# A change to a kernel

A Trainium2 kernel in raw Bass. Each change is traced through the code before it is run; then its result is given, and at the end why.

## The inputs

From the reference program:

~~~python
D_MODEL = 1024
BATCH = 1
SEQ = 1024
DEPTH = 2
A_HEADS = 8
A_HEAD_DIM = 64
A_WIDTH = A_HEADS * A_HEAD_DIM
DILATED_PATTERNS = ((128, 1), (512, 4), (2048, 16))
A_HALF_STEPS = 64
A_BLOCK = 64
REL_BUCKETS = 32
REL_MAX_DISTANCE = 1024
B_HEADS = 4
B_KEY_DIM = 128
B_VAL_DIM = 256
B_K_WIDTH = B_HEADS * B_KEY_DIM
B_V_WIDTH = B_HEADS * B_VAL_DIM
B_GATE_RANK = 16
B_GATE_NORMALIZER = 16.0
C_HEADS = 12
C_HEAD_DIM = 128
C_WIDTH = C_HEADS * C_HEAD_DIM
MIX_WIDTH = A_WIDTH + B_V_WIDTH
AB_IN_WIDTH = 3 * A_WIDTH + 2 * B_K_WIDTH + B_V_WIDTH + 2 * B_GATE_RANK + MIX_WIDTH
C_IN_WIDTH = 5 * C_WIDTH
CHUNK = 32
N_EVEN = (DEPTH + 1) // 2
N_ODD = DEPTH // 2
NORM_EPS = 1e-5
DEEPNORM_ALPHA = (2 * DEPTH) ** 0.25
DEEPNORM_BETA = (8 * DEPTH) ** -0.25
DEPTH_2 = 1
GRID_W = 64
CTX_LEN = 256
CHUNK_2 = 64
CONV_W = 5
POOL_WINDOWS = (2, 4, 8, 16)
POOL_DIM = D_MODEL // 4
POOL_GROUP = POOL_DIM // len(POOL_WINDOWS)
SSD_DIM = 3 * D_MODEL // 8
SSD_HEAD_DIM = 64
EPS = 1e-6
def setup_inputs(seed=0):
    out = dict(first_inputs(seed))
    for name, value in second_inputs(seed + 1).items():
        if name != "x":
            out[name + "_2"] = value
    return out
def setup_inputs(seed=0):
    import zlib
    import numpy as np
    out = dict(_drawn_inputs(seed))
    spreads = {}
    factors = {'gla_gate_up': 2.981,
     'gla_gate_bias': 6.769,
     'gla_norm': 8.0,
     'hgrn_lower_bounds': 8.0,
     'hgrn_norm': 8.0,
     'rel_bias': 8.0,
     'ctx_2': 5.227,
     'c_ctx_2': 7.363,
     'norm1_g_2': 3.071,
     'norm2_g_2': 5.32,
     'pool_scale_2': 6.87,
     'ssd_conv_b_2': 8.0,
     'ssd_d_2': 200.0,
     'ssd_norm_g_2': 5.53,
     'gdn_norm_g_2': 8.0}
    for name, (base, spread) in spreads.items():
        noise = np.random.default_rng([zlib.crc32(name.encode()), seed]).standard_normal(out[name].shape)
        drawn = base * np.exp(spread * noise) if base else spread * noise
        out[name] = __import__('jax').numpy.asarray(drawn.astype(out[name].dtype))
    for name, factor in factors.items():
        out[name] = (out[name] * factor).astype(out[name].dtype)
    return out
~~~

## The kernel

This version passes the check below. Parts that the changes do not touch are left out, as marked.

~~~python
from contextlib import ExitStack
import numpy as np
import concourse.bass as bass
from concourse import mybir
F32 = mybir.dt.float32
I32 = mybir.dt.int32
U32 = mybir.dt.uint32
ALU = mybir.AluOpType
ACT = mybir.ActivationFunctionType
AX_X = mybir.AxisListType.X
P = 128
D = 1024
KB = D // P
SEQ = 1024
BANK = 512
def wait(eng, sem, value):
    if not isinstance(value, int) or value > 0:
        eng.wait_ge(sem, value)
# ... lines 19 to 34 left out
def prologue(nc, tag, src, dst, rel_bias, buckets, vectors, vpad, c, c_ctx, sT, weights, ring, low_w, low_at):
    T = SEQ // P
    with ExitStack() as ctx:
        sb = lambda n, s, d=F32: ctx.enter_context(nc.sbuf_tensor(f"{tag}_{n}", s, d))
        sem = own_semaphores(nc, ctx, tag)
        raw = sb("raw", [P, T, D])
        ident = sb("ident", [P, P])
# ... lines 42 to 49 left out
        bias_loaded, zeroed, made, scaled, stored = sem("bias_loaded"), sem("zeroed"), sem("made"), sem("scaled"), sem("stored")
# ... lines 51 to 138 left out
    u, f, before = 0, 0, 0
# ... lines 140 to 154 left out
def project(nc, tag, jobs, loaded=None):
    W = max(j.width for j in jobs)
    with ExitStack() as ctx:
        sb = lambda n, s, d=F32: ctx.enter_context(nc.sbuf_tensor(f"{tag}_{n}", s, d))
        sem = own_semaphores(nc, ctx, tag)
# ... lines 160 to 238 left out
    def __init__(self, sb, sem, pbank, jobs, slots, ring, banks, stages, lead=0, ready=()):
# ... lines 240 to 361 left out
SNAP1, PLAIN, SNAP21, SNAP22, JOIN22, JOIN21, LAST = range(7)
# ... lines 363 to 373 left out
    def __init__(self, sem, xT, xs, ring, wsum, stage, ps, units, slots, held, lead=0):
# ... lines 375 to 431 left out
        sp.wait_ge(self.added if i in self.BY_DVE else self.moved, self.nth[f])
# ... lines 433 to 508 left out
def project_halves(nc, tag, xT, xs, ring, wsum, stage, units, ahead, low_w, low_out):
    HK = KB // 2
    with ExitStack() as ctx:
        sem = own_semaphores(nc, ctx, tag)
        low = ctx.enter_context(nc.sbuf_tensor(f"{tag}_low", [2 * RANK, 2, BANK], F32))
        ps = [ctx.enter_context(nc.psum_tensor(f"{tag}_ps{b}", [P, BANK], F32)) for b in range(6)]
        ps_l = [ctx.enter_context(nc.psum_tensor(f"{tag}_ps_l{b}", [P, BANK], F32)) for b in range(2)]
# ... lines 516 to 564 left out
CH = 32
NCH = SEQ // CH
FWD, BWD = 0, 1
TILES = SEQ // P
# ... lines 569 to 592 left out
    rows = w.rearrange("(k p) n -> p k n", p=P)
# ... lines 594 to 596 left out
def projected_scan(nc, tag, heads, xT, w, ring, bounds, out, gate_out, spill, q_scale):
# ... lines 598 to 601 left out
    C = heads * P
# ... lines 603 to 607 left out
    STEPS = heads * TILES
    SNAP1, PLAIN, SNAP21, SNAP22, JOIN22, JOIN21, LAST = range(7)
# ... lines 610 to 710 left out
    with ExitStack() as ctx:
        sb = lambda n, s, d=F32: ctx.enter_context(nc.sbuf_tensor(f"{tag}_{n}", s, d))
        sem = own_semaphores(nc, ctx, tag)
        pbank = lambda n: ctx.enter_context(nc.psum_tensor(f"{tag}_{n}", [P, BANK], F32))
# ... lines 715 to 737 left out
        ident = sb("ident", [P, P])
# ... lines 739 to 1189 left out
        def _(act):
            def take(f):
# ... lines 1192 to 1218 left out
                elif i == LAST:
                    act.wait_ge(added, added_at[f - LAST + JOIN21])
# ... lines 1221 to 1235 left out
            def move_keys(h, p):
                act.wait_ge(turned, carried(h, p) + 1)
                wait(act, upd_done, carried(h, max(0, p - 1)))
                act.activation(k_tok[:, p % 2, :, :], ps_a[(TILES * h + p) % 2][:, 0:2 * P].rearrange("p (d c) -> p d c", d=2), ACT.Copy).then_inc(ktok_done, 1)
            def move_out(g):
                act.wait_ge(out_done, g + 1)
                wait(act, stored[g % 2], 32 * (g // 2))
                act.activation(o_stage[:, g % 2, :, :], ps_a[g % 2][:, 2 * P:4 * P].rearrange("p (d c) -> p d c", d=2), ACT.Copy).then_inc(out_moved, 1)
# ... lines 1244 to 1281 left out
def close_layer(nc, tag, x, x_next, xT_next, o, gate, gain, w_out, ln_gain, ln_bias, V, alpha, ahead, attn=None, attn_heads=0):
# ... lines 1283 to 1285 left out
    W = A + WO
    NB = W // P
# ... lines 1288 to 1292 left out
    with ExitStack() as ctx:
        sb = lambda n, s, d=F32: ctx.enter_context(nc.sbuf_tensor(f"{tag}_{n}", s, d))
        sem = own_semaphores(nc, ctx, tag)
        pbank = lambda n: ctx.enter_context(nc.psum_tensor(f"{tag}_{n}", [P, BANK], F32))
# ... lines 1297 to 1299 left out
        ident = sb("ident", [P, P])
        of, ob = sb("of", [P, 2, WO]), sb("ob", [P, WO])
        gt = sb("gt", [P, 2, W])
        xt = sb("xt", [P, 2, D])
# ... lines 1304 to 1326 left out
        summed, squared, gated = sem("summed"), sem("squared"), sem("gated")
# ... lines 1328 to 1350 left out
        def _(sp):
# ... lines 1352 to 1360 left out
            def load_x(i, b):
                wait(sp, z_moved, 2 * i + (b - 1))
                sp.dma_start(xt[:, b, :], x[rows(i, b), :]).then_inc(x_loaded[b], 16)
# ... lines 1364 to 1389 left out
        def _(pool):
# ... lines 1391 to 1394 left out
            def front(i, b):
                n = 2 * i + b
                pool.wait_ge(loaded[b], 32 * i + 32)
                pool.tensor_tensor(of[:, b, :], of[:, b, :], ob[:, :], ALU.add).then_inc(summed, 1)
# ... lines 1399 to 1419 left out
        def _(act):
            act.wait_ge(consts, 1)
            def front(i, b):
# ... lines 1423 to 1428 left out
                act.wait_ge(summed, n + 1)
# ... lines 1430 to 1435 left out
            def move_y(i, b):
                n = 2 * i + b
                for g in range(NB // 4):
                    act.wait_ge(y_turned, 3 * n + g + 1)
                    wait(act, z_made, n)
                    act.activation(yT[:, 4 * g:4 * g + 4, :], ps_y[g][:, :].rearrange("p (j c) -> p j c", j=4), ACT.Copy).then_inc(y_moved, 1)
            def move_x(i, b):
                for h in range(2):
                    act.wait_ge(x_turned, 4 * i + 2 * b + h + 1)
                    act.activation(xT_next[:, 4 * h:4 * h + 4, rows(i, b)],
                                   ps_x[h][:, :].rearrange("p (j c) -> p j c", j=4), ACT.Copy).then_inc(x_moved, 1)
# ... lines 1447 to 1612 left out
def dilated_attention(nc, tag, qT, kT, vpad, vectors, attn, xT, xs, ring, wsum, bg_stage, units, sT, ada_w, ada):
# ... lines 1614 to 1620 left out
    with ExitStack() as ctx:
        sb = lambda n, s, d=F32: ctx.enter_context(nc.sbuf_tensor(f"{tag}_{n}", s, d))
        sem = own_semaphores(nc, ctx, tag)
        pbank = lambda n: ctx.enter_context(nc.psum_tensor(f"{tag}_{n}", [P, BANK], F32))
# ... lines 1625 to 1628 left out
        ident = sb("ident", [P, P])
        s_sb = sb("s_sb", [P, 2, 2, 256])
        pT = sb("pT", [P, 2, 2, 2, P])
        shift = sb("shift", [P, 2, 2])
# ... lines 1633 to 1645 left out
        weighted, summed, row_moved = (sem(n) for n in ("weighted", "summed", "row_moved"))
# ... lines 1647 to 1772 left out
        def _(pe):
# ... lines 1774 to 1804 left out
            def total(u):
# ... lines 1806 to 1808 left out
                pe.matmul(ps_a[0:1, 0:n * ADA_W], ones[:, :], acc[:, u % 2, 0:n, :], start=True, stop=True).then_inc(summed, 1)
# ... lines 1810 to 1825 left out
        def _(dve):
            def bias(g):
# ... lines 1828 to 1839 left out
                dve.tensor_scalar(shift[:, s % 2, :], stage[:, s, P:P + 2], -0.125, None, ALU.mult).then_inc(biased, 1)
            def weigh(u, kb, r):
                if kb == 0 and r == 0:
                    dve.wait_ge(ada_loaded[u % 2], 16 * (u // 2 + 1))
                    wait(dve, summed, u - 1)
# ... lines 1845 to 1872 left out
        def _(act):
# ... lines 1874 to 1881 left out
            def move(g):
# ... lines 1883 to 1886 left out
                act.activation(pT[:, s % 2, :, 0:n, :], ps_t[:, :].rearrange("p (h c q) -> p h c q", h=2, q=P)[:, :, 0:n, :], ACT.Copy).then_inc(p_moved, 1)
            def move_row(u):
                n = rows_of(u)
                act.wait_ge(summed, u + 1)
                wait(act, ada_stored, 16 * u)
                act.activation(row[:, 0:n, :], ps_a[0:1, 0:n * ADA_W].rearrange("p (r c) -> p r c", c=ADA_W), ACT.Copy).then_inc(row_moved, 1)
# ... lines 1893 to 1909 left out
def low_rank_scan(nc, tag, heads, V, qT, kT, vals, lowT, up, gate_bias, out, g_scale, q_scale, xT, jobs):
# ... lines 1911 to 1915 left out
    STEPS = heads * TILES
    LEAD = 4
    C = heads * P
    with ExitStack() as ctx:
        sb = lambda n, s, d=F32: ctx.enter_context(nc.sbuf_tensor(f"{tag}_{n}", s, d))
        sem = own_semaphores(nc, ctx, tag)
        pbank = lambda n: ctx.enter_context(nc.psum_tensor(f"{tag}_{n}", [P, BANK], F32))
        low, ups, shift = sb("low", [2 * CH, SEQ]), sb("ups", [2 * CH, C]), sb("shift", [P, 2, heads])
# ... lines 1924 to 1934 left out
        mask, ident, hold = sb("mask", [P, 2, P]), sb("ident", [P, P]), sb("hold", [1, 2])
# ... lines 1936 to 2218 left out
        def _(act):
            def gates(h, half):
# ... lines 2221 to 2223 left out
                for d in range(2):
                    act.activation(z[:, d, half * BANK:(half + 1) * BANK], ps_z[d][:, :], ACT.Identity, bias=shift[:, d, h:h + 1]).then_inc(z_moved, 1)
# ... lines 2226 to 2243 left out
            def move_keys(h, p):
                act.wait_ge(turned, carried(h, p) + 1)
                wait(act, upd_done, carried(h, max(0, p - 1)))
                act.activation(k_tok[:, p % 2, :, :], ps_k[:, 0:2 * P].rearrange("p (d c) -> p d c", d=2), ACT.Copy).then_inc(ktok_done, 1)
            def move_out(g):
                act.wait_ge(out_done, g + 1)
                wait(act, stored[g % 2], 32 * (g // 2))
                act.activation(o_stage[:, g % 2, :, :], ps_o[:, 0:2 * V].rearrange("p (d c) -> p d c", d=2), ACT.Copy).then_inc(out_moved, 1)
            for d in range(2):
                act.dma_start(ups[rank_rows(d), :], up[d]).then_inc(low_loaded, 16)
                with nc.allow_non_contiguous_dma(reason="a bias for each partition"):
                    act.dma_start(shift[:, d, :], gate_bias[d].rearrange("(c p) -> p c", p=P)).then_inc(low_loaded, 16)
# ... lines 2256 to 2287 left out
def close_and_modulate(nc, tag, x, x_next, hT, context, hcT, o, gate, gain, w_out, ln_gain, ln_bias, alpha, norm_g, ada, ada_bias):
    W = o[0].shape[1]
    H, NB = W // P, W // P
    CT = CTX // P
    LEFT = 640
    with ExitStack() as ctx:
        sb = lambda n, s, d=F32: ctx.enter_context(nc.sbuf_tensor(f"{tag}_{n}", s, d))
        sem = own_semaphores(nc, ctx, tag)
        pbank = lambda n: ctx.enter_context(nc.psum_tensor(f"{tag}_{n}", [P, BANK], F32))
# ... lines 2297 to 2300 left out
        ident = sb("ident", [P, P])
        of, ob, gt = (sb(n, [P, 2, W]) for n in ("of", "ob", "gt"))
        xt, y, yT = sb("xt", [P, 2, D]), sb("y", [P, W]), sb("yT", [P, NB, P])
        z, xn, squares = sb("z", [P, D]), sb("xn", [P, 2, D]), sb("squares", [P, D], mybir.dt.bfloat16)
        scaled, out = sb("scaled", [P, D]), sb("out", [P, D])
# ... lines 2306 to 2318 left out
        (summed, squared, gated, var_done, std_done, opened, y_done, y_turned, y_moved, z_made, z_moved,
         lvar_done, lstd_done, centred, x_done, m_std_done, scaled_done, h_done, h_turned, h_moved) = (sem(n) for n in names)
# ... lines 2321 to 2330 left out
        def _(sp):
# ... lines 2332 to 2337 left out
            def load_x(n):
                wait(sp, z_moved, 2 * (n - 1))
                sp.dma_start(xt[:, n % 2, :], x[n * P:(n + 1) * P, :]).then_inc(x_loaded[n % 2], 16)
# ... lines 2341 to 2351 left out
            scale, shift = slice(D, 2 * D), slice(0, D)
# ... lines 2353 to 2372 left out
        def _(pool):
# ... lines 2374 to 2378 left out
            def total(n):
                b = n % 2
                pool.wait_ge(loaded[b], 32 * (n // 2 + 1))
                pool.tensor_tensor(of[:, b, :], of[:, b, :], ob[:, b, :], ALU.add).then_inc(summed, 1)
# ... lines 2383 to 2399 left out
            def shifted(n):
                c = right if n == FINAL else slice(0, D)
                pool.wait_ge(scaled_done, place[False, n] + 1)
                if n:
                    pool.wait_ge(h_turned, 2 * place[False, n - 1] + 2)
                pool.tensor_tensor(out[:, c], scaled[:, c], m_shift[:, 0, c], ALU.add).then_inc(h_done, 1)
            def shifted_context(t):
                pool.wait_ge(scaled_done, place[True, t] + 1)
                pool.tensor_tensor(ctx_rows[t], scaled[:, :], m_shift[:, 1, :], ALU.add).then_inc(h_done, 1)
# ... lines 2409 to 2420 left out
        def _(act):
# ... lines 2422 to 2425 left out
            def head_norms(n):
                act.wait_ge(summed, n)
# ... lines 2428 to 2437 left out
            def move_y(n):
                for g in range(NB // 4):
                    act.wait_ge(y_turned, 3 * n + g + 1)
                    wait(act, z_made, 2 * n)
                    act.activation(yT[:, 4 * g:4 * g + 4, :], ps_y[g][:, :].rearrange("p (j c) -> p j c", j=4), ACT.Copy).then_inc(y_moved, 1)
# ... lines 2443 to 2448 left out
            def move_h(m):
                context_rows, t = order_h[m]
                dst = hcT if context_rows else hT
                for h in range(2):
                    act.wait_ge(h_turned, 2 * m + h + 1)
                    act.activation(dst[:, 4 * h:4 * h + 4, t * P:(t + 1) * P],
                                   ps_h[h][:, :].rearrange("p (j c) -> p j c", j=4), ACT.Copy).then_inc(h_moved, 1)
# ... lines 2456 to 2484 left out
        def _(pe):
# ... lines 2486 to 2494 left out
            def turn_h(m):
                context_rows, t = order_h[m]
                src = ctx_rows[t] if context_rows else out
                pe.wait_ge(h_done, m + 1)
                if (context_rows, t) == (False, FINAL):
                    pe.wait_ge(h_left, 1)
                for h in range(2):
                    wait(pe, h_moved, 2 * m + h - 1)
                    for j in range(4):
                        k = 4 * h + j
                        last = pe.transpose(ps_h[h][:, j * P:(j + 1) * P], src[:, k * P:(k + 1) * P], ident[:, :])
                    last.then_inc(h_turned, 1)
# ... lines 2507 to 2524 left out
        def _(dve):
# ... lines 2526 to 2561 left out
            def scale(m, rows, row):
                dve.wait_ge(m_std_done, m + 1)
                dve.reciprocal(mrstd[:, :], mstd[:, :])
                wait(dve, h_done, m)
# ... lines 2566 to 2591 left out
            def last_shift():
                dve.wait_ge(h_turned, 2 * place[False, FINAL - 1] + 2)
                dve.drain()
                dve.tensor_tensor(out[:, left], scaled[:, left], m_shift[:, 0, left], ALU.add).then_inc(h_left, 1)
# ... lines 2596 to 2619 left out
class Convolution:
    GROUPS = ((0, 4), (4, 8), (8, 10))
# ... lines 2622 to 2625 left out
        self.taps, self.shift = sb("taps", [P, TAPS, NT]), sb("shift", [P, NT])
        self.acc, self.out, self.stage = sb("acc", [P, 2, CONV_W]), sb("out", [P, 2, CONV_W]), sb("stage", [P, 2, T2, P])
        self.ident, self.makes = ident, makes
# ... lines 2629 to 2649 left out
    def load_taps(self, sp):
        with self.nc.allow_non_contiguous_dma(reason="taps and biases for each partition"):
            for j in range(TAPS):
                sp.dma_start(self.taps[:, j, :], self.w[j].rearrange("(n p) -> p n", p=P)).then_inc(self.w_loaded, 16)
            if self.bias is not None:
                sp.dma_start(self.shift[:, :], self.bias.rearrange("(n p) -> p n", p=P)).then_inc(self.w_loaded, 16)
# ... lines 2656 to 2659 left out
        rows = slice(n * P, (n + 1) * P)
# ... lines 2661 to 2687 left out
    def silu(self, act, n):
# ... lines 2689 to 2693 left out
        act.activation(self.out[:, n % 2, m], self.acc[:, n % 2, m], ACT.Silu,
                       bias=self.shift[:, n:n + 1] if self.bias is not None else 0.0).then_inc(self.out_done, 1)
    def move(self, act, n, g):
# ... lines 2697 to 2700 left out
        act.activation(self.stage[:, n % 2, a:b, :], self.bank(n, g)[:, 0:(b - a) * P].rearrange("p (t c) -> p t c", c=P),
                       ACT.Copy).then_inc(self.moved, 1)
# ... lines 2703 to 2725 left out
        self.raw, self.shift, self.rate = sb("dec_raw", [P, T2, N]), sb("dec_shift", [P, N]), sb("dec_rate", [P, N])
# ... lines 2727 to 2729 left out
        both, total = pbank("dec_ps_both"), pbank("dec_ps_total")
# ... lines 2731 to 2793 left out
def project_and_convolve(nc, tag, ident, mask, by_rows, by_columns, context, weights, at, conv_w, tok, first_jobs, jobs, ahead, *tables):
    PARTS = ((HALO, 0, BANK), (HALO + BANK, BANK, BANK), (CTX_AT, None, CTX))
    PER = 2
    with ExitStack() as ctx:
        sb = lambda n, s, d=F32: ctx.enter_context(nc.sbuf_tensor(f"{tag}_{n}", s, d))
        sem = own_semaphores(nc, ctx, tag)
        pbank = lambda n: ctx.enter_context(nc.psum_tensor(f"{tag}_{n}", [P, BANK], F32))
# ... lines 2801 to 2894 left out
        def _(act):
            def take(n, part):
# ... lines 2897 to 2900 left out
                act.activation(conv.u[:, n % 2, at_u:at_u + span], ps[(3 * n + part) % 2][:, 0:span], ACT.Copy).then_inc(u_moved, 1)
# ... lines 2902 to 2952 left out
STEPS = T2
# ... lines 2954 to 2966 left out
    rows = lambda a: a.rearrange("(t p) c -> p t c", p=P)
# ... lines 2968 to 2970 left out
def ssd_scan(nc, tag, mask, inputs, z, dt, cum, from_start, to_end, whole, logs, y_out):
# ... lines 2972 to 2975 left out
    with ExitStack() as ctx:
        sb = lambda n, s, d=F32: ctx.enter_context(nc.sbuf_tensor(f"{tag}_{n}", s, d))
        sem = own_semaphores(nc, ctx, tag)
        pbank = lambda n: ctx.enter_context(nc.psum_tensor(f"{tag}_{n}", [P, BANK], F32))
# ... lines 2980 to 2984 left out
        inter, both = sb("inter", [P, 2, SW]), sb("both", [P, 2, SW])
# ... lines 2986 to 3199 left out
def gdn_prepare(nc, tag, ident, mask, tok, beta, cum, logs, k_n, qT, kT, H, S, beta_rows, diag, attn_out, jobs, ready, ahead):
# ... lines 3201 to 3203 left out
    with ExitStack() as ctx:
        sb = lambda n, s, d=F32: ctx.enter_context(nc.sbuf_tensor(f"{tag}_{n}", s, d))
        sem = own_semaphores(nc, ctx, tag)
        pbank = lambda n: ctx.enter_context(nc.psum_tensor(f"{tag}_{n}", [P, BANK], F32))
        strict, rows = sb("strict", [P, SUB, SUB]), sb("rows", [P, 2, 2, SUB])
# ... lines 3209 to 3220 left out
        (loaded, consts, squared, std_done, normed, turned, t_moved, r_made, kk_made, kq_made,
         arg_done, kk_moved, exp_done, kq_done, h_done, beta_turned, beta_moved, beta_stored, diag_stored, rows_clear, rows_loaded) = (sem(n) for n in names)
# ... lines 3223 to 3229 left out
        def _(sp):
# ... lines 3231 to 3245 left out
            for k, t in enumerate(TILE_ORDER):
# ... lines 3247 to 3251 left out
                sp.wait_ge(h_done, k + 1)
# ... lines 3253 to 3271 left out
        def _(pool):
# ... lines 3273 to 3288 left out
            for k, t in enumerate(TILE_ORDER):
                pool.wait_ge(exp_done, k + 1)
                pool.wait_ge(kk_moved, 2 * k + 2)
                pool.tensor_tensor(H[:, t, :, :], kk[:, k % 2, :, :], dec[:, k % 2, :, :], ALU.mult).then_inc(h_done, 1)
# ... lines 3293 to 3347 left out
        def _(dve):
# ... lines 3349 to 3372 left out
            def args(k, d):
                t = TILE_ORDER[k]
                dve.wait_ge(r_made, 2 * k + 2 - d)
                if d == 1:
                    wait(dve, h_done, k - 1)
# ... lines 3378 to 3420 left out
        def _(act):
            act.wait_ge(beta_turned, 1)
            act.activation(beta_T[0:2 * T2 * GH, :], ps_t[0][0:2 * T2 * GH, 0:P], ACT.Copy).then_inc(beta_moved, 1)
# ... lines 3424 to 3430 left out
            for k, t in enumerate(TILE_ORDER):
                bg.move(act, LEAD + 3 * k)
                for m, dst in enumerate((qT, kT)):
                    act.wait_ge(turned, 2 * k + m + 1)
                    act.activation(dst[:, :, t * P:(t + 1) * P], ps_t[m][:, 0:PAIRS * P].rearrange("p (g i) -> p g i", g=PAIRS),
                                   ACT.Copy).then_inc(t_moved, 1)
                bg.move(act, LEAD + 3 * k + 1)
                act.wait_ge(kk_made, k + 1)
                wait(act, h_done, k - 1)
                for m in range(2):
                    out = kk[:, k % 2, :, :].rearrange("p (g m) i -> p m g i", m=2)[:, m]
                    act.activation(out, ps_t[m][:, 0:PAIRS * P].rearrange("p (g i) -> p g i", g=PAIRS), ACT.Copy).then_inc(kk_moved, 1)
# ... lines 3443 to 3454 left out
def gdn_base(nc, tag, ident, beta, S, diag, lower_rows, upper_rows, jobs, ready, levels):
    MIDDLE = 4
    PARTS = sum(j.units * j.fills for j in jobs)
    with ExitStack() as ctx:
        sb = lambda n, s, d=F32: ctx.enter_context(nc.sbuf_tensor(f"{tag}_{n}", s, d))
        sem = own_semaphores(nc, ctx, tag)
        pbank = lambda n: ctx.enter_context(nc.psum_tensor(f"{tag}_{n}", [P, BANK], F32))
# ... lines 3462 to 3467 left out
        R, L, E, F, M, nb32, nb64 = levels
# ... lines 3469 to 3549 left out
        def _(act):
            def turn(b):
                act.wait_ge(base_done, b + 1)
                act.activation(S_T[:, b, 0, :, :], S[:, b, 0, :, :].rearrange("p j i -> p i j"), ACT.Copy).then_inc(base_turned[0], 1)
# ... lines 3554 to 3558 left out
def gdn_levels(nc, tag, ident, H, lower_rows, upper_rows, inv_out, xbcT, conv_w, conv_b, xbc, bcT, levels):
    with ExitStack() as ctx:
        sb = lambda n, s, d=F32: ctx.enter_context(nc.sbuf_tensor(f"{tag}_{n}", s, d))
        sem = own_semaphores(nc, ctx, tag)
        pbank = lambda n: ctx.enter_context(nc.psum_tensor(f"{tag}_{n}", [P, BANK], F32))
        R, L, E, F, M, nb32, nb64 = levels
        F_T, X = (sb(n, [P, 2, GH, P]) for n in ("F_T", "X"))
        W = [sb(f"W{d}", [P, 2, GH, P]) for d in range(2)]
# ... lines 3567 to 3580 left out
        bank = lambda b, w=P: b[:, 0:3 * w].rearrange("p (h i) -> p h i", i=w)
# ... lines 3582 to 3632 left out
        def _(pe):
# ... lines 3634 to 3660 left out
            def x64(k):
                for h in range(GH):
                    if h % 3 == 0:
                        pe.wait_ge(m_done, 2 * k + 1 + h // 3 if k + 1 == T2 else 2 * k + 3 + h // 3)
                    last = pe.matmul(ps_a[h // 3][:, (h % 3) * P:(h % 3 + 1) * P], H[:, TILE_ORDER[k], h, :], E[:, k % 2, h, :], start=True, stop=True)
# ... lines 3666 to 3694 left out
        def _(act):
            def place(k):
# ... lines 3697 to 3699 left out
                for q, dst in ((0, F), (1, E), (2, E), (3, F)):
                    half = low if q < 2 else high
                    last = act.activation(dst[quarter(q), k % 2, :, half], ps_p[quarter(q), 0:2 * SUB * GH].rearrange("p (h i) -> p h i", i=2 * SUB), ACT.Copy)
                last.then_inc(p_moved, 1)
            place(0)
            for k in range(T2):
# ... lines 3706 to 3708 left out
                for g in range(2):
# ... lines 3710 to 3713 left out
                    act.activation(F_T[:, k % 2, three(g), :], bank(ps_f[g]), ACT.Copy).then_inc(f_moved, 1)
# ... lines 3715 to 3781 left out
def gdn_scan(nc, tag, inv, attn, tok, k_n, qT, kT, beta, from_start, to_end, whole, gate_ab, norm_g, y_out, next_loads):
    with ExitStack() as ctx:
        sb = lambda n, s, d=F32: ctx.enter_context(nc.sbuf_tensor(f"{tag}_{n}", s, d))
        sem = own_semaphores(nc, ctx, tag)
        pbank = lambda n: ctx.enter_context(nc.psum_tensor(f"{tag}_{n}", [P, BANK], F32))
# ... lines 3787 to 3792 left out
        inter, both = pair("inter", [P, 2, GW]), pair("both", [P, GW])
# ... lines 3794 to 3797 left out
        ps_k, ps_q, ps_n, ps_o = ([pbank(f"ps_{n}{d}") for d in range(2)] for n in "kqno")
# ... lines 3799 to 3801 left out
        kw_done, vb_done, k_made, q_made, resid_done, new_made, new_moved = (both_of(n) for n in
            ("kw_done", "vb_done", "k_made", "q_made", "resid_done", "new_made", "new_moved"))
# ... lines 3804 to 3811 left out
        LAST = STEPS - 1
# ... lines 3813 to 3845 left out
        def _(pool):
# ... lines 3847 to 3857 left out
            def ahead(s):
# ... lines 3859 to 3862 left out
                if s < LAST:
# ... lines 3864 to 3880 left out
            for s in range(STEPS):
                if 0 < s < LAST:
# ... lines 3883 to 3894 left out
            add(LAST)
        @block.tensor
        def _(pe):
            pe.wait_ge(cleared, 1)
            for s in range(STEPS):
# ... lines 3900 to 3905 left out
                if s >= FIRST:
                    for d in DIRS:
                        wait(pe, inter_done[d], s - FIRST)
                        for g in range(PAIRS):
                            last = pe.matmul(ps_q[d][:, g * P:(g + 1) * P], qT[:, g, cols[d]], state[d][:, g * P:(g + 1) * P], start=True, stop=True)
                        last.then_inc(q_made[d], 1)
# ... lines 3912 to 3918 left out
                if s < LAST:
# ... lines 3920 to 3935 left out
        def _(dve):
# ... lines 3937 to 3970 left out
            for s in range(STEPS):
# ... lines 3972 to 3980 left out
                if s >= FIRST:
                    for d in DIRS:
                        c = GC + d * GH
                        dve.wait_ge(q_made[d], s - FIRST + 1)
                        dve.tensor_tensor(by_head(inter[d][:, s % 2, :]), by_head(ps_q[d][:, 0:GW]), spread(from_start[:, order(s, d), c:c + GH], GH, GE), ALU.mult).then_inc(inter_done[d], 1)
# ... lines 3986 to 3988 left out
                if s < LAST:
# ... lines 3990 to 4002 left out
            output(LAST)
            scale(LAST - 1)
            squares(LAST)
            scale(LAST)
        @block.scalar
        def _(act):
# ... lines 4009 to 4014 left out
            for s in range(STEPS):
                for d in DIRS:
# ... lines 4017 to 4019 left out
                    act.activation(new[d][:, :], ps_n[d][:, 0:GW], ACT.Copy).then_inc(new_moved[d], 1)
# ... lines 4021 to 4025 left out
            roots(LAST)
EXPERTS = 16
# ... lines 4028 to 4030 left out
class PoolBranch:
# ... lines 4032 to 4065 left out
        ones, counts, inv, u, part, WIDE = self.ones, self.counts, self.inv, self.u, self.part, self.WIDE
# ... lines 4067 to 4118 left out
    def finish(self, act):
        act.wait_ge(self.loaded, 32)
        for g in range(4):
            for h in range(2):
                act.wait_ge(self.made, 2 * g + h + 1)
                act.activation(self.yT[self.part(g), g // 2, h * BANK:(h + 1) * BANK], self.ps[g % 2][h][self.part(g), :], ACT.Copy,
                               scale=self.scale[self.part(g), g // 2:g // 2 + 1]).then_inc(self.y_done, 1)
def mix_and_route(nc, tag, x, x_next, h, pool_uT, pool_w, pool_scale, spare, y_ssd, y_gdn, w_out, ada, ada_bias, norm_g, router_w, idx, gates, start_weights):
    POOLB = 2
    NY = KB - POOLB
    E = EXPERTS
# ... lines 4130 to 4135 stand in the diff
        pbank = lambda n: ctx.enter_context(nc.psum_tensor(f"{tag}_{n}", [P, BANK], F32))
        w = sb("w", [P, KB, D])
        pT = sb("pT", [P, POOLB, SEQ])
        gate, gain, shift = sb("gate", [P, D]), sb("gain", [P, D]), sb("shift", [P, D])
        y = sb("y", [P, 2, 2, SW])
        xt = sb("xt", [P, 2, D])
        yT = sb("yT", [P, 2, NY, P])
        part = sb("part", [P, 2, D])
        scaled, out = sb("scaled", [P, D]), sb("out", [P, 2, D])
# ... lines 4145 to 4164 stand in the diff
             "h_moved", "l_made", "shifted", "exp_done", "aff_done", "a_turned", "picked", "back"))
        block = ctx.enter_context(nc.Block())
        @block.sync
        def _(sp):
            def load(t):
                rows = slice(t * P, (t + 1) * P)
                wait(sp, summed, t - 1)
                wait(sp, turned, 2 * (t - 1))
                for src, dst in ((y_ssd, y[:, t % 2, 0, :]), (x, xt[:, t % 2, :])):
                    sp.dma_start(dst, src[rows, :]).then_inc(loaded[t % 2], 16)
                for r in range(P // GRID_W):
                    sp.dma_start(y[r * GRID_W:(r + 1) * GRID_W, t % 2, 1, :],
                                 y_gdn.rearrange("(w r) c -> r w c", r=GRID_H)[t * (P // GRID_W) + r]).then_inc(loaded[t % 2], 16)
            branch.load(sp)
            load(0)
            sp.dma_start(w[:, :, :], w_out.rearrange("(k p) n -> p k n", p=P)).then_inc(w_loaded, 16)
            for dst, src in ((gate[:, :], ada[0, GATE:GATE + D]), (out[:, 0, :], ada_bias[GATE:GATE + D])):
                sp.dma_start(dst, row_to_all(src, D)).then_inc(gate_loaded, 16)
# ... lines 4183 to 4189 stand in the diff
                sp.dma_start(x_next[rows, :], part[:, t % 2, :]).then_inc(x_stored[t % 2], 16)
                sp.wait_ge(h_done, t + 1)
                sp.dma_start(h[rows, :], out[:, t % 2, :]).then_inc(h_stored[t % 2], 16)
            load(1)
            for t in range(TILES):
                if t + 2 < TILES:
                    load(t + 2)
                else:
                    start_weights(sp, t + 2 - TILES)
                store(t)
            for b in range(2):
                sp.wait_ge(x_stored[b], 8 * TILES)
                sp.wait_ge(h_stored[b], 8 * TILES)
        @block.gpsimd
        def _(pool):
            make_identity(pool, ident)
# ... lines 4206 to 4211 stand in the diff
            def finish_h(t):
                pool.wait_ge(scaled_done, t + 1)
# ... lines 4214 to 4220 stand in the diff
        @block.tensor
        def _(pe):
            pe.wait_ge(consts, 1)
            def turn(t):
                pe.wait_ge(loaded[t % 2], 16 * (2 + P // GRID_W) * (t // 2 + 1))
                wait(pe, t_moved, 2 * t)
                for g in range(2):
# ... lines 4228 to 4237 left out
                last.then_inc(made, 1)
            def turn_h(t):
                pe.wait_ge(h_done, t + 1)
                wait(pe, h_moved, 2 * t)
                for g in range(2):
                    for j in range(4):
# ... lines 4244 to 4256 stand in the diff
            pe.wait_ge(w_loaded, 16)
            for t in range(TILES):
                mix(t)
                if t + 1 < TILES:
                    turn(t + 1)
# ... lines 4262 to 4271 stand in the diff
            last.then_inc(a_turned, 1)
            pe.wait_ge(picked, 1)
            pe.transpose(ps_h[0][:, 0:ROWS], where_f[:, :], ident[0:ROWS, 0:ROWS])
            pe.transpose(ps_h[0][:, ROWS:2 * ROWS], best_f[:, :], ident[0:ROWS, 0:ROWS]).then_inc(back, 1)
        @block.scalar
        def _(act):
            act.wait_ge(consts, 1)
            def move_y(t):
                for g in range(2):
                    act.wait_ge(turned, 2 * t + g + 1)
                    wait(act, made, t - 1)
                    act.activation(yT[:, t % 2, 3 * g:3 * g + 3, :], ps_t[g][:, 0:3 * P].rearrange("p (j c) -> p j c", j=3),
                                   ACT.Copy).then_inc(t_moved, 1)
            def norm(t):
                b = t % 2
                act.wait_ge(summed, t + 1)
                act.activation(junk[:, :], part[:, b, :], ACT.Square, accum_out=ss[:, b:b + 1])
                act.drain()
                act.activation(std[:, b:b + 1], ss[:, b:b + 1], ACT.Sqrt, scale=1.0 / D, bias=eps[:, 0:1]).then_inc(std_done, 1)
# ... lines 4291 to 4300 stand in the diff
                if t + 1 < TILES:
# ... lines 4302 to 4309 stand in the diff
        def _(dve):
            branch.average(dve)
            dve.wait_ge(gate_loaded, 32)
            dve.tensor_tensor(gate[:, :], gate[:, :], out[:, 0, :], ALU.add)
            dve.drain()
            def modulation():
                added = [hT[:, b, :, :].rearrange("p k c -> p (k c)") for b in range(2)]
                dve.wait_ge(vecs_loaded, 80)
                dve.scalar_tensor_tensor(out=scaled[:, :], in0=scaled[:, :], scalar=1.0, in1=added[0], op0=ALU.add, op1=ALU.add)
                dve.tensor_tensor(shift[:, :], shift[:, :], added[1], ALU.add).then_inc(vecs_done, 1)
                dve.drain()
                dve.tensor_tensor(gain[:, :], gain[:, :], scaled[:, :], ALU.mult)
                dve.drain()
            def gate_part(t):
                dve.wait_ge(made, t + 1)
                wait(dve, x_stored[t % 2], 16 * (t // 2))
                wait(dve, scaled_done, t - 1)
                for g in range(2):
# ... lines 4328 to 4333 stand in the diff
                dve.reciprocal(rstd[:, b:b + 1], std[:, b:b + 1])
                dve.drain()
# ... lines 4336 to 4341 stand in the diff
                    modulation()
                scale(t)
            dve.wait_ge(l_made, TILES)
            logits = ps_l[:, 0:TILES * E].rearrange("p (t e) -> p t e", e=E)
            along = lambda t: t[:, :].rearrange("p (t e) -> p t e", e=1).to_broadcast([P, TILES, E])
            dve.tensor_reduce(top[:, :], logits, AX_X, ALU.max)
            dve.drain()
            dve.tensor_tensor(aff[:, :, :], logits, along(top), ALU.subtract).then_inc(shifted, 1)
# ... lines 4350 to 4355 left out
            over = top[:, :].rearrange("p (c t e) -> p c t e", c=2, e=1).to_broadcast([P, 2, TILES // 2, E])
            for c in range(2):
                last = dve.tensor_tensor(halves[:, :, c * SECOND:c * SECOND + E], by_half(aff[:, :, :])[:, c], over[:, c], ALU.mult)
            last.then_inc(aff_done, 1)
            dve.wait_ge(a_turned, 1)
            dve.tensor_copy(affT[:, :], ps_z[0][0:ROWS, :])
            for r in range(CAP // 8):
                c = slice(8 * r, 8 * r + 8)
                dve.drain()
                dve.max(best[:, c], affT[:, :])
                dve.drain()
                dve.max_index(where[:, c], best[:, c], affT[:, :])
                if r < CAP // 8 - 1:
                    dve.drain()
                    dve.match_replace(affT[:, :], best[:, c], affT[:, :], NINF)
            dve.drain()
            for turned_list, found in ((best_f, best), (where_f, where)):
                dve.tensor_copy(turned_list[0:SECOND, :], found[0:SECOND, :])
                last = dve.tensor_copy(turned_list[SECOND:ROWS, :], found[SECOND:ROWS, ::-1])
            last.then_inc(picked, 1)
            dve.wait_ge(back, 1)
            dve.tensor_copy(lists[:, :, :], ps_h[0][:, 0:2 * ROWS].rearrange("p (n e) -> p n e", n=2))
            dve.drain()
            (at_a, at_b), (best_a, best_b) = ((lists[:, n, 0:E], lists[:, n, SECOND:ROWS]) for n in range(2))
# ... lines 4380 to 4392 left out
    sb = lambda n, s: ctx.enter_context(nc.sbuf_tensor(f"{tag}_{n}", s, F32))
    sem = own_semaphores(nc, ctx, tag)
    wg, wu, wd = sb("wg", [P, 2, KB, FF]), sb("wu", [P, 2, KB, FF]), sb("wd", [P, 2, FF // P, D])
    return (wg, wu, wd, [sem("gu_loaded0"), sem("gu_loaded1")], [sem("d_loaded0"), sem("d_loaded1")])
def experts_and_norm(nc, tag, h, idx, gates, weights, w_gate, w_up, w_down, total, ada, ada_bias, gate_at, gain, out):
    FB = FF // P
    with ExitStack() as ctx:
        sb = lambda n, s, d=F32: ctx.enter_context(nc.sbuf_tensor(f"{tag}_{n}", s, d))
        sem = own_semaphores(nc, ctx, tag)
        pbank = lambda n: ctx.enter_context(nc.psum_tensor(f"{tag}_{n}", [P, BANK], F32))
        ident = sb("ident", [P, P])
# ... lines 4404 to 4420 left out
        names = ("consts", "ready", "vecs_loaded", "idx_set", "turned", "t_moved", "g_made", "u_made", "g_act", "hid_done", "h_turned",
                 "h_moved", "d_made", "y_done", "added", "std_done", "normed")
        (consts, ready, vecs_loaded, idx_set, turned, t_moved, g_made, u_made, g_act, hid_done, h_turned, h_moved,
# ... lines 4424 to 4475 left out
        def _(dve):
# ... lines 4477 to 4483 left out
            def one(i, b, more):
# ... lines 4485 to 4492 left out
                dve.wait_ge(h_turned, n)
# ... lines 4494 to 4516 left out
        def _(act):
            def move_x(n, b):
                for g in range(2):
                    act.wait_ge(turned, 2 * n + g + 1)
                    act.activation(xT[:, b, 4 * g:4 * g + 4, :], ps_t[g][:, :].rearrange("p (j c) -> p j c", j=4), ACT.Copy).then_inc(t_moved, 1)
            def one(i, b, more):
# ... lines 4523 to 4528 left out
                act.wait_ge(h_turned, n + 1)
                act.wait_ge(d_made, n)
                act.activation(hidT[:, :, :], ps_h[:, :].rearrange("p (j c) -> p j c", j=FB), ACT.Copy).then_inc(h_moved, 1)
# ... lines 4532 to 4544 left out
        def _(pe):
# ... lines 4546 to 4554 left out
            def one(i, b, more):
# ... lines 4556 to 4572 left out
                last.then_inc(h_turned, 1)
# ... lines 4574 to 4591 left out
def network(nc, x, w_in_ab, gla_gate_up, gla_gate_bias, gla_norm, w_out_ab, w_in_c, hgrn_bounds, hgrn_norm, w_out_c,
# ... lines 4593 to 4597 left out
    A, B, C = 512, 1024, 1536
# ... lines 4599 to 4602 left out
    with nc.sbuf_tensor("xT", [P, KB, SEQ], F32) as xT:
# ... lines 4604 to 4607 left out
        with nc.sbuf_tensor("sT", [P, KB, 2], F32) as sT:
# ... lines 4609 to 4614 left out
            with ExitStack() as shared:
# ... lines 4616 to 4618 left out
                with nc.sbuf_tensor("l0_low_w", [P, KB, 2 * RANK], F32) as low_w:
# ... lines 4620 to 4625 left out
        with nc.sbuf_tensor("hgrn_ring", [P, 3, KB, 2 * P], F32) as ring:
# ... lines 4627 to 4648 left out
    with ExitStack() as outer, ExitStack() as right:
# ... lines 4650 to 4653 left out
        ident = outer.enter_context(nc.sbuf_tensor("ident", [P, P], F32))
        mask = outer.enter_context(nc.sbuf_tensor("mask", [P, 2, P], F32))
        with nc.sbuf_tensor("hT", [P, KB, SEQ], F32) as hT:
            with nc.sbuf_tensor("hcT", [P, KB, CTX], F32) as hcT:
                close_and_modulate(nc, "end1", x1, x2, hT, ctx_2[0], hcT, hgrn_o, gate_l1, hgrn_norm[0], w_out_c[0], ln_gain[1], ln_bias[1], alpha,
                                   norm1_g_2[0], ada, ada_b_2[0])
                first_w = right.enter_context(nc.sbuf_tensor("gdnp_first_w", [P, KB, P], F32, side="right"))
                with nc.sbuf_tensor("hT_cols", [P, KB, SEQ], F32) as hT_cols:
                    project_and_convolve(nc, "in2", ident, mask, hT, hT_cols, hcT, w, qkv_at, gdn_conv_w_2[0], qkv, [
# ... lines 4663 to 4668 left out
            with ExitStack() as ctx:
# ... lines 4670 to 4672 left out
                with nc.sbuf_tensor("gdn_H", [P, T2, GH, P], F32) as H, ExitStack() as upper:
                    with nc.sbuf_tensor("gdn_S", [P, 2, 2, SUB, SUB], F32) as S, nc.sbuf_tensor("gdnb_first_w", [P, KB, P], F32) as pool_first:
                        gdn_prepare(nc, "gdnp", ident, mask, qkv, beta, cum, logs, k_n, qT, kT, H, S, beta_rows, diag, attn_out, [
                            Job(CHANNEL, hT, SEQ, w, xbc_at, 128, 7, xbcT[:, lat]),
# ... lines 4677 to 4679 left out
                        levels = [level(n, 2, GH, P) for n in ("R", "L", "E", "F")] + [level("M", 2, GH, 2 * SUB)] + [level(n, T2, GH) for n in ("nb32", "nb64")]
                        gdn_base(nc, "gdnb", ident, beta, S, diag, lower_rows, upper_rows, [
                            Job(CHANNEL, hT, SEQ, w, 0, 128, 2, poolT),
                            Job(TOKEN, hT, SEQ, w, 2 * P, 192, 2, z),
                        ], [pool_first], levels)
                    gdn_levels(nc, "gdnl", ident, H, lower_rows, upper_rows, inv_out, xbcT, ssd_conv_w_2[0], ssd_conv_b_2[0], xbc, bcT, levels)
                inputs, loads = ssd_inputs(hT, sb("ssd_bc_T", [P, 4, ROWS2]), xbc, bcT, ssd_d_2[0], ssd_norm_g_2[0])
# ... lines 4687 to 4720 left out
~~~

## The check

Each version is built for the chip and then run in the instruction-level simulator with its race detector on. The run must end, and the outputs must be finite and agree with the reference within bounds. A version can fail by a data race, a semaphore race, a deadlock, NaN or inf, wrong values, a read of memory that it has not written, or a refusal by the build. The simulator fills memory that was never written with NaN and refuses most reads of bytes that still belong to an earlier tile. The race detector takes semaphore waits and drains, with what follows from them, as order. Queue order serves between TensorE's matmuls and transposes, except in the row-tile case below; on another engine it does not order a compute instruction's write after an earlier compute instruction's read, whatever the distance. It also counts as data races, when nothing orders them, two engines on one PSUM bank and 32-partition quadrant, reads included; two matmuls from different row tiles of one tiling mode into one bank and quadrant; and two Pool instructions in which different Q7 cores both read or both write the same 16 partitions, the cores being counted from each operand's start partition. A wait on an engine's compute instruction covers its earlier compute instructions. Most reads of SBUF or PSUM bytes last written under another tensor's name are refused, padding included.

## Change 1, to the kernel above

~~~diff
--- before.py
+++ after.py
@@ -4130,6 +4130,9 @@
     SECOND = 32
     ROWS = SECOND + E
     GATE, SHIFT, SCALE = 2 * D, 3 * D, 4 * D
+    GROUP = 32
+    GROUPS = P // GROUP
+    LAST = TILES - 1
     with ExitStack() as ctx:
         sb = lambda n, s, d=F32: ctx.enter_context(nc.sbuf_tensor(f"{tag}_{n}", s, d))
         sem = own_semaphores(nc, ctx, tag)
@@ -4145,20 +4148,22 @@
         junk = sb("junk", [P, D], mybir.dt.bfloat16)
         ss, std, rstd, eps = (sb(n, [P, 2]) for n in ("ss", "std", "rstd", "eps"))
         hT = sb("hT", [P, 2, KB, P])
-        rw, ident = sb("rw", [P, KB, E]), sb("ident", [P, P])
+        rw, ident = sb("rw", [P, KB, GROUP]), sb("ident", [P, P])
+        sel, quarters = sb("sel", [P, E]), sb("quarters", [P, P])
         aff = sb("aff", [P, TILES, E])
         halves = sb("halves", [P, TILES // 2, SECOND + E])
         top, total = sb("top", [P, TILES]), sb("total", [P, TILES])
-        affT = sb("affT", [ROWS, SEQ // 2])
+        affT = xt[0:ROWS, 0, 0:SEQ // 2]
         best, where = sb("best", [ROWS, CAP]), sb("where", [ROWS, CAP], U32)
         best_f, where_f = sb("best_f", [ROWS, CAP]), sb("where_f", [ROWS, CAP])
         lists, ahead, apart = sb("lists", [P, 2, ROWS]), sb("ahead", [P, E]), sb("apart", [P, E])
         ps_t, ps_z, ps_h = ([pbank(f"ps_{n}{g}") for g in range(2)] for n in "tzh")
-        ps_l = pbank("ps_l")
+        ps_l, ps_q = pbank("ps_l"), pbank("ps_q")
         branch = PoolBranch(nc, sb, sem, pool_uT, pool_w, pool_scale, spare, (ps_z, ps_h), pT)
         w_loaded, gate_loaded, vecs_loaded, rw_loaded, consts = (sem(n) for n in ("w_loaded", "gate_loaded", "vecs_loaded", "rw_loaded", "consts"))
         loaded = [sem("loaded0"), sem("loaded1")]
         x_stored, h_stored = [sem("x_stored0"), sem("x_stored1")], [sem("h_stored0"), sem("h_stored1")]
+        q_made, q_moved, rw_clear = (sem(n) for n in ("q_made", "q_moved", "rw_clear"))
         (vecs_done, turned, t_moved, made, gated, summed, std_done, scaled_done, h_done, h_turned, h_moved, l_made,
          shifted, exp_done, aff_done, a_turned, picked, back) = (sem(n) for n in (
              "vecs_done", "turned", "t_moved", "made", "gated", "summed", "std_done", "scaled_done", "h_done", "h_turned",
@@ -4183,7 +4188,8 @@
             for dst, src in ((scaled[:, :], ada[0, SCALE:SCALE + D]), (hT[:, 0, :, :].rearrange("p k c -> p (k c)"), ada_bias[SCALE:SCALE + D]), (gain[:, :], norm_g),
                              (shift[:, :], ada[0, SHIFT:SHIFT + D]), (hT[:, 1, :, :].rearrange("p k c -> p (k c)"), ada_bias[SHIFT:SHIFT + D])):
                 sp.dma_start(dst, row_to_all(src, D)).then_inc(vecs_loaded, 16)
-            sp.dma_start(rw[:, :, :], router_w.rearrange("(k p) e -> p k e", p=P)).then_inc(rw_loaded, 16)
+            sp.wait_ge(rw_clear, 1)
+            sp.dma_start(rw[:, :, 0:E], router_w.rearrange("(k p) e -> p k e", p=P)).then_inc(rw_loaded, 16)
             def store(t):
                 rows = slice(t * P, (t + 1) * P)
                 sp.wait_ge(summed, t + 1)
@@ -4206,6 +4212,13 @@
             pool.memset(eps[:, :], EPS2)
             pool.drain()
             branch.pad(pool)
+            pool.memset(rw[:, :, :], 0.0).then_inc(rw_clear, 1)
+            pool.memset(sel[:, :], 0.0)
+            pool.drain()
+            for n in range(GROUPS):
+                rows = slice(GROUP * n, GROUP * n + E)
+                pool.tensor_copy(sel[rows, :], ident[rows, rows])
+                pool.drain()
             pool.memset(halves[:, :, :], 0.0)
             pool.drain()
             pool.memset(ident[0:1, 0:1], 1.0).then_inc(consts, 1)
@@ -4214,7 +4227,7 @@
                 wait(pool, h_turned, 2 * (t - 1))
                 wait(pool, h_stored[t % 2], 16 * (t // 2))
                 pool.tensor_tensor(out[:, t % 2, :], scaled[:, :], shift[:, :], ALU.add).then_inc(h_done, 1)
-            for t in range(TILES):
+            for t in range(LAST):
                 pool.wait_ge(gated, t + 1)
                 pool.tensor_tensor(part[:, t % 2, :], part[:, t % 2, :], xt[:, t % 2, :], ALU.add).then_inc(summed, 1)
                 finish_h(t)
@@ -4244,13 +4257,19 @@
                         k = 4 * g + j
                         last = pe.transpose(ps_h[g][:, j * P:(j + 1) * P], out[:, t % 2, k * P:(k + 1) * P], ident[:, :])
                     last.then_inc(h_turned, 1)
-            def logits(t):
+            def by_group(t):
                 pe.wait_ge(h_moved, 2 * t + 2)
                 if t == 0:
                     pe.wait_ge(rw_loaded, 16)
+                wait(pe, q_moved, t - 1)
                 for k in range(KB):
-                    last = pe.matmul(ps_l[:, t * E:(t + 1) * E], hT[:, t % 2, k, :], rw[:, k, :], start=(k == 0), stop=(k == KB - 1))
-                last.then_inc(l_made, 1)
+                    rows = slice(GROUP * (k % GROUPS), GROUP * (k % GROUPS + 1))
+                    last = pe.matmul(ps_q[rows, t % 2 * P:(t % 2 + 1) * P], rw[:, k, :], hT[:, t % 2, k, :],
+                                     start=(k < GROUPS), stop=(k >= KB - GROUPS), skip_group_check=True)
+                last.then_inc(q_made, 1)
+            def logits(t):
+                pe.wait_ge(q_moved, t + 1)
+                pe.matmul(ps_l[:, t * E:(t + 1) * E], quarters[:, :], sel[:, :], start=True, stop=True).then_inc(l_made, 1)
             turn(0)
             branch.project(pe)
             pe.wait_ge(branch.y_done, 8)
@@ -4262,10 +4281,15 @@
                 if t:
                     turn_h(t - 1)
                 if t > 1:
-                    logits(t - 2)
-            logits(TILES - 2)
-            turn_h(TILES - 1)
-            logits(TILES - 1)
+                    by_group(t - 2)
+                if t > 2:
+                    logits(t - 3)
+            by_group(LAST - 1)
+            logits(LAST - 2)
+            turn_h(LAST)
+            logits(LAST - 1)
+            by_group(LAST)
+            logits(LAST)
             pe.wait_ge(aff_done, 1)
             for t in range(TILES // 2):
                 last = pe.transpose(ps_z[0][0:ROWS, t * P:(t + 1) * P], halves[:, t, :], ident[:, :])
@@ -4291,10 +4315,14 @@
             def move_h(t):
                 for g in range(2):
                     act.wait_ge(h_turned, 2 * t + g + 1)
-                    wait(act, l_made, t - 1)
+                    wait(act, q_made, t - 1)
                     if t == 0:
                         act.wait_ge(vecs_done, 1)
                     act.activation(hT[:, t % 2, 4 * g:4 * g + 4, :], ps_h[g][:, :].rearrange("p (j c) -> p j c", j=4), ACT.Copy).then_inc(h_moved, 1)
+            def move_groups(t):
+                act.wait_ge(q_made, t + 1)
+                wait(act, l_made, t)
+                act.activation(quarters[:, :], ps_q[:, t % 2 * P:(t % 2 + 1) * P], ACT.Copy).then_inc(q_moved, 1)
             move_y(0)
             branch.finish(act)
             for t in range(TILES):
@@ -4302,8 +4330,13 @@
                     move_y(t + 1)
                 if t:
                     move_h(t - 1)
+                if t > 1:
+                    move_groups(t - 2)
+                if t == LAST:
+                    move_groups(LAST - 1)
                 norm(t)
-            move_h(TILES - 1)
+            move_h(LAST)
+            move_groups(LAST)
             act.wait_ge(shifted, 1)
             act.activation(aff[:, :, :], aff[:, :, :], ACT.Exp).then_inc(exp_done, 1)
         @block.vector
@@ -4328,6 +4361,9 @@
                     c = slice(g * BANK, (g + 1) * BANK)
                     last = dve.tensor_tensor(part[:, t % 2, c], ps_z[g][:, :], gate[:, c], ALU.mult)
                 last.then_inc(gated, 1)
+                if t == LAST:
+                    dve.drain()
+                    dve.tensor_tensor(part[:, t % 2, :], part[:, t % 2, :], xt[:, t % 2, :], ALU.add).then_inc(summed, 1)
             def scale(t):
                 b = t % 2
                 dve.wait_ge(std_done, t + 1)
@@ -4336,6 +4372,11 @@
                 wait(dve, h_done, t)
                 dve.scalar_tensor_tensor(out=scaled[:, :], in0=part[:, b, :], scalar=rstd[:, b:b + 1], in1=gain[:, :],
                                          op0=ALU.mult, op1=ALU.mult).then_inc(scaled_done, 1)
+                if t == LAST:
+                    wait(dve, h_turned, 2 * (t - 1))
+                    wait(dve, h_stored[b], 16 * (t // 2))
+                    dve.drain()
+                    dve.tensor_tensor(out[:, b, :], scaled[:, :], shift[:, :], ALU.add).then_inc(h_done, 1)
             for t in range(TILES):
                 gate_part(t)
                 if t == 0:
~~~

### Trace

**1. The hunks, in order.**
- Constants: `GROUP = 32`, `GROUPS = 4`, `LAST = 7`.
- `rw` widens to `[P, KB, 32]`; new `sel` `[P, 16]` and `quarters` `[P, P]`; `affT` becomes the view `xt[0:48, 0, 0:512]`; new bank `ps_q`; new semaphores `q_made`, `q_moved`, `rw_clear`.
- SP: waits on `rw_clear`, loads `rw[:, :, 0:E]`.
- Pool: clears `rw` and `sel`, copies four blocks of `ident` into `sel`; its loop stops at t = 6.
- PE: `by_group` writes `ps_q`; `logits` is one matmul of `quarters` by `sel` into `ps_l`; the call order changes.
- ACT: `move_h` waits on `q_made`; new `move_groups` copies `ps_q` to `quarters`.
- DVE: takes the last `summed` add and the last `h_done` add.

**2. Space and legality.** PSUM holds `ps_t`, `ps_z`, `ps_h` (6), `ps_l` and `ps_q`: 8 of 8 banks, provided `branch` allocates none; it is handed `(ps_z, ps_h)`. SBUF gains 512 + 64 + 512 bytes and loses 2048. The `by_group` outputs start at partitions 0, 32, 64, 96 with M = 32, K = 128. The Trainium skill, "TensorE: Matmul & The Clock Gate", allows these column positions, but also notes a fault on the bus of quadrant 3; whether the build refuses partition 96 is not shown. All `by_group` matmuls share row tile 0.

**3. Accumulation.** k = 0..3 start quadrants 0..3; k = 4..7 add to them. The Trainium skill, "PSUM — Partial Sum Buffer", states that a first matmul clears the bits, not the data, of the bank on the quadrants it writes. So the four groups are independent, and the other column half keeps its data. Row 32n + e holds expert e over blocks n and n + 4. Rows 32n + 16 to 32n + 31 hold zeros from the cleared columns of `rw`. `logits` sums rows 32n + e through `sel`, which gives the full logit for each token.

**4. Building `sel` and `rw`.** The memset of `sel`, the drain and the copies are in order, with a drain after each copy. `ident[rows, rows]` is 16 × 16, matching `sel[rows, :]`; both operands start on the same partition, so the same core counts. PE waits on `consts`, incremented after the final drain. The `rw` memset precedes the DMA through `rw_clear`. Can that wait hang? It stands after `branch.load(sp)` and `load(0)`. The body of `branch.pad` is left out, but anything it could await from SP before that point has been issued.

**5. The `ps_q` bank, PE against ACT.** Both column halves lie in one bank on all four quadrants. `by_group(t)` has `wait(pe, q_moved, t - 1)`, which covers `move_groups(t - 2)` only. Can `by_group(t)` overlap the read in `move_groups(t - 1)`? PE also waits `h_moved >= 2t + 2`, the second copy of `move_h(t)`, and a wait on an ACT instruction covers earlier ones. ACT order: loop trip s runs `move_h(s - 1)` and then `move_groups(s - 2)`.
- Trip 2: `move_h(1)`, then `move_groups(0)`. Trip 3: `move_h(2)`, then `move_groups(1)`.
- `by_group(1)`, on PE trip 3, waits `h_moved >= 4`, which is `move_h(1)`. `move_groups(0)` comes after it on ACT, so it is not covered. `wait(pe, q_moved, 0)` is skipped.

Other PE waits before `by_group(1)` may cover it. PE trip 3 runs `mix(3)`, `turn(4)`, `turn_h(2)`, `by_group(1)`.
- `turn_h(2)` waits `h_done >= 3`. That is Pool `finish_h(2)`, after `scaled_done >= 3`, from DVE `scale(2)`, after `std_done >= 3`, from ACT `norm(2)`.
- `norm(2)` closes ACT trip 2, after `move_groups(0)`, and it holds a drain as well.

So `move_groups(0)` completes before `by_group(1)`. In general `by_group(t)` follows `turn_h(t + 1)`, hence `norm(t + 1)`, hence `move_groups(t - 1)`. This holds for t = 1..5, the last being `turn_h(6)` then `by_group(5)` on PE trip 7.

**6. The tail of that bank.** `by_group(6)` comes right after PE trip 7 and must follow `move_groups(5)`, which ACT runs on trip 7 after `move_h(6)`.
- Its own waits: `h_moved >= 14` is `move_h(6)`; `q_moved >= 5` is `move_groups(4)`.
- Earlier PE waits on trip 7: `turn_h(6)` reaches `norm(6)`, on ACT trip 6; `logits(4)` waits `q_moved >= 5`. The lines of `mix` are left out; its inputs come from `move_y(7)`, on ACT trip 6.
- `logits(5)`, with `q_moved >= 6`, comes after `by_group(6)`, not before.

`move_groups(5)` waits `q_made >= 6` and `l_made >= 5`, both given on PE trip 7, before `by_group(6)`. Once `move_h(6)` ends, ACT reads `ps_q[:, 128:256]` while PE writes `ps_q[rows, 0:128]`. The columns differ, but the bank and quadrants are the same. The PSUM page counts disjoint columns in one bank and quadrant as a collision, and the check counts it as a data race. No printed wait orders the two in either direction.

`by_group(7)` is safe: `logits(6)` waits `q_moved >= 7` first.

**7. `quarters` and `hT`.** `move_groups(t)` waits `l_made >= t`, so `logits(t - 1)` has read `quarters`. `move_h(t)` waits `q_made >= t - 1`, so `by_group(t - 2)` has read that slot of `hT`.

**8. Deadlock at the tail.** ACT trip 7: `move_groups(6)` needs `q_made >= 7` and `l_made >= 6`. PE gives both, needing only `move_h(6)` and `move_groups(5)`. `norm(7)` follows, then DVE's `h_done`, then `turn_h(7)`. In the middle, ACT trip 4 `move_groups(2)` needs `logits(1)` on PE trip 4, which needs `move_groups(1)` from trip 3. No cycle appears.

**9. Semaphores with two incrementers.** DVE's `summed` on t = 7 follows `scale(6)`, which waited `std_done >= 7`, after `summed >= 7`. DVE's `h_done` follows `wait(dve, h_done, 7)`. Both counts stay ordered. DVE's read of `xt[:, 1, :]` follows `made >= 8`, and `turn(7)` waited for that load. The write to `out[:, 1, :]` waits `h_turned >= 12` and `h_stored[1] >= 48`, which cover `turn_h(5)` and `store(5)`.

**10. `affT` on `xt` slot 0.** The last reader is Pool's add at t = 6, which precedes `summed = 7`, already behind DVE through `std_done`. No load follows `load(6)` on that slot, and the tensor name is unchanged.

**11. Forecast.** Values, space and semaphore counts hold. The one fault is the unordered pair `by_group(LAST - 1)` and `move_groups(5)` on bank `ps_q`, which has no ordering on any schedule. A build refusal of the partition-96 output remains a smaller possibility. The version is expected to fail with a PSUM bank conflict.

Verdict before the run: it fails with a data race (chance of passing: 7 in 100).

### Result

The version failed with a data race.

~~~text
PsumBankConflict: PSUM bank conflict (core 0): PE WRITE(mix_ps_q) and the earlier Activation READ(mix_ps_q) both use PSUM bank 7, partitions 0-31, and nothing orders them: the earlier instruction is Activation instruction #1660 and engine PE is only synchronized with Activation instructions through #1659.
Prior Instruction I-27326 : ACT Activation wait:S[mix_l_made]>=5 out=[dt.float32@mix_quarters_set:[[128, 128], [1, 128]]] in=[dt.float32@mix_ps_q_set+128:[[512, 128], [1, 128]], 0, 1, 0] func=ActivationFunctionType.Copy  update:S[mix_q_moved]++1
Current Instruction I-27136 :  PE Matmult wait:S[mix_q_moved]>=5 out=[dt.float32@mix_ps_q_set:[[512, 32], [1, 128]]] in=[dt.float32@mix_hT_set:[[2048, 128], [1, 128]], dt.float32@mix_rw_set:[[256, 128], [1, 32]]] start_tensor_calc=True stop_tensor_calc=False tile_size=(128, 32) tile_position=(0, 0) 
~~~

## Trying a fix

Step 6 found this: ACT's read at `mix_ps_q+128` behind `l_made>=5` is `move_groups(5)`, and PE's matmul behind `q_moved>=5` is `by_group(6)`. A repair can make `by_group(t)` wait for `move_groups(t - 1)`; its own `wait` line does so at every t.

~~~diff
--- before.py
+++ after.py
@@ -4262,5 +4262,5 @@
                 if t == 0:
                     pe.wait_ge(rw_loaded, 16)
-                wait(pe, q_moved, t - 1)
+                wait(pe, q_moved, t)
                 for k in range(KB):
                     rows = slice(GROUP * (k % GROUPS), GROUP * (k % GROUPS + 1))
~~~

`by_group(6)` now needs `q_moved >= 6`, which `move_groups(5)` gives. That copy needs only `q_made >= 6` and `l_made >= 5`, both issued on PE trip 7, so no cycle forms; earlier trips already imply the order, and `by_group(7)` follows `logits(6)`. No space or count changes. What remains is a second fault behind the first, in the `affT` view, the handed-over adds or the new summation order of the router. Chance of passing: 88 in 100.

The patched version passed the check.

The run confirms that the one-line wait cures the fault and shows no second one; the patched version was not run on a chip. The patch gives up the overlap of `by_group(6)` with `move_groups(5)`. By the printed lines, placing `logits(LAST - 2)` before `by_group(LAST - 1)` would mend it too.

## Why change 1 failed

The deciding rule is that two engines must not use one bank and quadrant without order, even on disjoint columns; the check and the Trainium skill, "PSUM — Partial Sum Buffer", agree on it. The kernel before the change had no `ps_q`: PE wrote each tile's logits straight into `ps_l`, and the first reader, DVE, waited for all of them. A chip would be harmed whenever the two accesses overlap: that page reports a collision error and wrong read data.

The trace in hindsight. The forecast was right, for the right cause, and step 6 decided it. That step rested in part on the left-out lines of `mix`; the message settles that no wait there covers the read. Step 2's doubt about partition 96 is settled for the build, since the patched version keeps that output. Step 4 guessed about the unseen `branch.pad`; the patched version runs to the end. The trace named no second fault, and the run shows none.

To carry over. When a change double-buffers by column halves inside one PSUM bank, check that each matmul is ordered, by its own wait or by a chain of waits, against the other engine's reads of the other half in the same quadrants as well. Check the calls after the loop separately, since an indirect chain of waits that orders the loop trips may be missing there.
